# Re-planned chunk schedule for the FFN down projection: new fast-pair groups and some low parts made by DMA

A Trainium2 kernel in raw Bass, reviewed for correctness before it was run.

## The reference

~~~python
import math
import jax
import jax.numpy as jnp
from jax import lax
import numpy as np
D_MODEL = 2048
BATCH = 1
SEQ = 256
DEPTH = 2
N_MIXERS = 2
N_HEADS = 8
HEAD_DIM = 128
V_DIM = 2 * HEAD_DIM
ATTN_WIDTH = N_HEADS * V_DIM
DIFF_QKV_COLS = 2 * N_HEADS * HEAD_DIM * 2 + N_HEADS * V_DIM
SW_GROUPS = ((128, 1), (512, 4), (2048, 16))
N_SW_GROUPS = len(SW_GROUPS)
SW_STEPS = 128
SW_GROUP_COLS = 2 * N_HEADS * HEAD_DIM + N_HEADS * V_DIM
BLOCK = 128
NUM_BUCKETS = 32
MAX_DISTANCE = 2048
D_FF = 5632
CONV_WIDTH = 3
EPS = 1e-6
NEG = -1e30
N_DIFF_LAYERS = (DEPTH + 1) // 2
N_DIL_LAYERS = DEPTH // 2
kernel_name = "hybrid_diffattn_dilated_convffn"
def rmsnorm(x, g):
    xf = x.astype(jnp.float32)
    y = xf * lax.rsqrt(jnp.mean(xf * xf, axis=-1, keepdims=True) + EPS)
    return (y * g.astype(jnp.float32)).astype(x.dtype)
def t5_bucket(dist):
    max_exact = NUM_BUCKETS // 2
    n = jnp.maximum(dist, 0)
    nf = jnp.maximum(n, 1).astype(jnp.float32)
    large = max_exact + (jnp.log(nf / max_exact) / math.log(MAX_DISTANCE / max_exact)
                         * (NUM_BUCKETS - max_exact)).astype(jnp.int32)
    large = jnp.minimum(large, NUM_BUCKETS - 1)
    return jnp.where(n < max_exact, n, large)
def diff_attention(h, w_qkv, q_gain, k_gain, lam, subln_g, w_o, rel_bias, layer_idx):
    B, S, _ = h.shape
    qkv = h @ w_qkv
    nqk = 2 * N_HEADS * HEAD_DIM
    q, k, v = jnp.split(qkv, [nqk, 2 * nqk], axis=-1)
    q = rmsnorm(q.reshape(B, S, N_HEADS, 2, HEAD_DIM), q_gain)
    k = rmsnorm(k.reshape(B, S, N_HEADS, 2, HEAD_DIM), k_gain)
    v = v.reshape(B, S, N_HEADS, V_DIM)
    lam_init = 0.8 - 0.6 * math.exp(-0.3 * layer_idx)
    lf = lam.astype(jnp.float32)
    lam_full = jnp.exp(jnp.sum(lf[0] * lf[1])) - jnp.exp(jnp.sum(lf[2] * lf[3])) + lam_init
    scale = HEAD_DIM ** -0.5
    nq = S // BLOCK
    q_blocks = q.reshape(B, nq, BLOCK, N_HEADS, 2, HEAD_DIM).transpose(1, 0, 2, 3, 4, 5)
    k_pos = jnp.arange(S)
    def block_fn(args):
        qb, start = args
        q_pos = start + jnp.arange(BLOCK)
        dist = q_pos[:, None] - k_pos[None, :]
        bias = jnp.moveaxis(rel_bias[t5_bucket(dist)], -1, 0).astype(jnp.float32)
        logits = jnp.einsum('bqhme,bkhme->bhmqk', qb, k).astype(jnp.float32) * scale + bias[:, None]
        logits = jnp.where(dist >= 0, logits, NEG)
        p = jax.nn.softmax(logits, axis=-1)
        a = p[:, :, 0] - lam_full * p[:, :, 1]
        return jnp.einsum('bhqk,bkhe->bqhe', a.astype(v.dtype), v)
    o = lax.map(block_fn, (q_blocks, jnp.arange(nq, dtype=jnp.int32) * BLOCK))
    o = o.transpose(1, 0, 2, 3, 4).reshape(B, S, N_HEADS, V_DIM)
    o = rmsnorm(o, subln_g) * (1.0 - lam_init)
    return o.reshape(B, S, ATTN_WIDTH) @ w_o
def dilated_attention(h, w_qkv, q_gain, k_gain, w_o, rel_bias):
    B, S, _ = h.shape
    qkv = (h @ w_qkv).reshape(B, S, N_SW_GROUPS, SW_GROUP_COLS)
    nqk = N_HEADS * HEAD_DIM
    scale = HEAD_DIM ** -0.5
    a_idx = jnp.arange(BLOCK)
    b_idx = jnp.arange(2 * BLOCK)
    dist_sub = a_idx[:, None] + BLOCK - b_idx[None, :]
    in_window = (dist_sub >= 0) & (dist_sub <= SW_STEPS)
    outs, lses = [], []
    for g, (window, dil) in enumerate(SW_GROUPS):
        q, k, v = jnp.split(qkv[:, :, g], [nqk, 2 * nqk], axis=-1)
        q = rmsnorm(q.reshape(B, S, N_HEADS, HEAD_DIM), q_gain[g])
        k = rmsnorm(k.reshape(B, S, N_HEADS, HEAD_DIM), k_gain[g])
        v = v.reshape(B, S, N_HEADS, V_DIM)
        L = S // dil
        nb = -(-L // BLOCK)
        Lp = nb * BLOCK
        def to_blocks(t):
            e = t.shape[-1]
            t = t.reshape(B, L, dil, N_HEADS, e)
            t = jnp.pad(t, ((0, 0), (0, Lp - L), (0, 0), (0, 0), (0, 0)))
            return t.reshape(B, nb, BLOCK, dil, N_HEADS, e)
        def with_prev(t):
            prev = jnp.pad(t[:, :-1], ((0, 0), (1, 0), (0, 0), (0, 0), (0, 0), (0, 0)))
            return jnp.concatenate([prev, t], axis=2)
        qb = to_blocks(q)
        kk = with_prev(to_blocks(k))
        vv = with_prev(to_blocks(v))
        bias = jnp.moveaxis(rel_bias[t5_bucket(dist_sub * dil)], -1, 0).astype(jnp.float32)
        key_valid = (jnp.arange(nb)[:, None] * BLOCK - BLOCK + b_idx[None, :]) >= 0
        mask = in_window[None] & key_valid[:, None, :]
        logits = jnp.einsum('bnqrhe,bnkrhe->bnrhqk', qb, kk).astype(jnp.float32) * scale + bias
        logits = jnp.where(mask[None, :, None, None], logits, NEG)
        m = jnp.max(logits, axis=-1, keepdims=True)
        p = jnp.exp(logits - m)
        l = jnp.sum(p, axis=-1, keepdims=True)
        o = jnp.einsum('bnrhqk,bnkrhe->bnqrhe', (p / l).astype(v.dtype), vv)
        lse = (m + jnp.log(l))[..., 0]
        o = o.reshape(B, Lp, dil, N_HEADS, V_DIM)[:, :L].reshape(B, S, N_HEADS, V_DIM)
        lse = lse.transpose(0, 1, 4, 2, 3).reshape(B, Lp, dil, N_HEADS)[:, :L].reshape(B, S, N_HEADS)
        outs.append(o)
        lses.append(lse)
    alpha = jax.nn.softmax(jnp.stack(lses, axis=0), axis=0)
    o = alpha[0][..., None] * outs[0] + alpha[1][..., None] * outs[1] + alpha[2][..., None] * outs[2]
    return o.astype(h.dtype).reshape(B, S, ATTN_WIDTH) @ w_o
def conv_ffn(h, w_up, conv_w, conv_b, w_down):
    u = h @ w_up
    c = u.shape[-1]
    u = lax.conv_general_dilated(u, conv_w[:, None, :].astype(u.dtype), window_strides=(1,),
                                 padding=[(CONV_WIDTH - 1, 0)],
                                 dimension_numbers=('NWC', 'WIO', 'NWC'),
                                 feature_group_count=c) + conv_b
    gate, val = jnp.split(u, 2, axis=-1)
    return (jax.nn.silu(gate) * val) @ w_down
def setup_inputs(seed: int = 0) -> dict:
    key = jax.random.key(seed)
    ks = jax.random.split(key, 20)
    f32 = jnp.float32
    nrm = lambda k, shape, s: jax.random.normal(k, shape, f32) * s
    gain = lambda k, shape: 1.0 + 0.02 * jax.random.normal(k, shape, f32)
    return {
        "x": jax.random.normal(ks[0], (BATCH, SEQ, D_MODEL), f32),
        "rel_bias": nrm(ks[1], (NUM_BUCKETS, N_HEADS), 0.2),
        "ln_mix": gain(ks[2], (DEPTH, D_MODEL)),
        "ln_ffn": gain(ks[3], (DEPTH, D_MODEL)),
        "a_w_qkv": nrm(ks[4], (N_DIFF_LAYERS, D_MODEL, DIFF_QKV_COLS), D_MODEL ** -0.5),
        "a_q_norm": gain(ks[5], (N_DIFF_LAYERS, HEAD_DIM)),
        "a_k_norm": gain(ks[6], (N_DIFF_LAYERS, HEAD_DIM)),
        "a_lambda": nrm(ks[7], (N_DIFF_LAYERS, 4, HEAD_DIM), 0.1),
        "a_subln": gain(ks[8], (N_DIFF_LAYERS, V_DIM)),
        "a_w_o": nrm(ks[9], (N_DIFF_LAYERS, ATTN_WIDTH, D_MODEL), ATTN_WIDTH ** -0.5),
        "b_w_qkv": nrm(ks[10], (N_DIL_LAYERS, D_MODEL, N_SW_GROUPS * SW_GROUP_COLS), D_MODEL ** -0.5),
        "b_q_norm": gain(ks[11], (N_DIL_LAYERS, N_SW_GROUPS, HEAD_DIM)),
        "b_k_norm": gain(ks[12], (N_DIL_LAYERS, N_SW_GROUPS, HEAD_DIM)),
        "b_w_o": nrm(ks[13], (N_DIL_LAYERS, ATTN_WIDTH, D_MODEL), ATTN_WIDTH ** -0.5),
        "f_w_up": nrm(ks[14], (DEPTH, D_MODEL, 2 * D_FF), D_MODEL ** -0.5),
        "f_conv_w": nrm(ks[15], (DEPTH, CONV_WIDTH, 2 * D_FF), CONV_WIDTH ** -0.5),
        "f_conv_b": nrm(ks[16], (DEPTH, 2 * D_FF), 0.02),
        "f_w_down": nrm(ks[17], (DEPTH, D_FF, D_MODEL), D_FF ** -0.5),
    }
def reference(x, rel_bias, ln_mix, ln_ffn, a_w_qkv, a_q_norm, a_k_norm, a_lambda, a_subln, a_w_o,
              b_w_qkv, b_q_norm, b_k_norm, b_w_o, f_w_up, f_conv_w, f_conv_b, f_w_down):
    h = x
    for i in range(DEPTH):
        y = rmsnorm(h, ln_mix[i])
        j = i // N_MIXERS
        if i % N_MIXERS == 0:
            h = h + diff_attention(y, a_w_qkv[j], a_q_norm[j], a_k_norm[j], a_lambda[j],
                                   a_subln[j], a_w_o[j], rel_bias, i)
        else:
            h = h + dilated_attention(y, b_w_qkv[j], b_q_norm[j], b_k_norm[j], b_w_o[j], rel_bias)
        h = h + conv_ffn(rmsnorm(h, ln_ffn[i]), f_w_up[i], f_conv_w[i], f_conv_b[i], f_w_down[i])
    return h
_drawn_inputs = setup_inputs
def setup_inputs(seed=0):
    import zlib
    import numpy as np
    out = dict(_drawn_inputs(seed))
    spreads = {}
    factors = {'ln_ffn': 3.289,
     'a_q_norm': 3.63,
     'a_k_norm': 4.001,
     'a_subln': 3.91,
     'b_q_norm': 23.109,
     'b_k_norm': 25.391,
     'f_conv_b': 3.319}
    for name, (base, spread) in spreads.items():
        noise = np.random.default_rng([zlib.crc32(name.encode()), seed]).standard_normal(out[name].shape)
        drawn = base * np.exp(spread * noise) if base else spread * noise
        out[name] = jnp.asarray(drawn.astype(out[name].dtype))
    for name, factor in factors.items():
        out[name] = (out[name] * factor).astype(out[name].dtype)
    return out
~~~

## The kernel before

This version passed the check below.

Parts that the change does not touch are left out, as marked.

~~~python
import math
from contextlib import ExitStack
import numpy as np
import concourse.bass as bass
from concourse import mybir
F32 = mybir.dt.float32
F32R = mybir.dt.float32r
I32 = mybir.dt.int32
ALU = mybir.AluOpType
ACT = mybir.ActivationFunctionType
AX = mybir.AxisListType
P = 128
SEQ, D = 256, 2048
M = SEQ // P
KB = D // P
H, HD, VD = 8, 128, 256
F = 5632
FB = F // P
EPS = 1e-6
SCALE = HD ** -0.5
BUCKETS, MAX_DISTANCE = 32, 2048
GROUPS = ((128, 1), (512, 4), (2048, 16))
G = len(GROUPS)
MASKED = -1e30
LAM_INIT = 0.8 - 0.6 * math.exp(-0.3 * 0)
W = 2048
SLOTS = 4
LEAD = 2
TWO = (("std", 0), ("std", 1), ("std", 2), ("std", 3), ("one", 4), ("std", 5), ("sum", 4), ("one", 6), ("sum", 6), ("std", 7))
THREE = (("std", 0), ("std", 1), ("std", 2), ("one", 4), ("std", 3), ("sum", 4), ("one", 5), ("sum", 5), ("one", 6), ("sum", 6),
         ("std", 7))
MIXED = (4, 5, 6)
UP_BY_DMA = (2,)
DOWN_BY_DMA = ()
PAIRS, HALVES = FB // 2, 2
UP_ENTRIES = [THREE if 0 < t < FB // 4 - 1 else TWO for t in range(FB // 4)]
def down_pass(plain, groups):
    order = [("std", j) for j in range(plain)]
    j = plain
    for size in groups:
        order += [("one", j), ("std", j + 1), ("sum", j)] + [("std", j + i) for i in range(2, size)]
        j += size
    order += [("std", i) for i in range(j, PAIRS)]
    assert sorted(j for what, j in order if what != "sum") == list(range(PAIRS))
    return order
DOWN_ENTRIES = [(what, p, j) for p, form in enumerate(((6, (2, 2, 3, 3, 2, 3)), (3, (3, 2, 2, 3, 3, 2, 3)))) for what, j in down_pass(*form)]
B_ENTRIES = tuple(("all", j) for j in range(4)) + THREE
MIX_PAIRS = len(MIXED)
B_ONES = [e for e, (what, j) in enumerate(B_ENTRIES) if what == "one"]
B_SUMS = [e for e, (what, j) in enumerate(B_ENTRIES) if what == "sum"]
A_ENTRIES = tuple(("all", j) for j in range(4)) + (
    ("std", 0), ("std", 1), ("std", 2), ("one", 4), ("std", 3), ("one", 5), ("sum", 4), ("sum", 5), ("one", 6), ("sum", 6),
    ("std", 7))
OUT_IN_HALVES = tuple(("left", j) for j in range(8)) + tuple(("right", j) for j in range(8))
OUT_IN_QUARTERS = (tuple(("left", j) for j in range(6)) + (("third", 0), ("third", 1), ("third", 2), ("left", 6), ("left", 7), ("third", 3))
                   + tuple(("fourth", i) for i in range(4)))
A_PAIRS = H // 2
A_ONES = [e for e, (what, j) in enumerate(A_ENTRIES) if what == "one"]
A_SUMS = [A_ENTRIES.index(("sum", A_ENTRIES[e][1])) for e in A_ONES]
A_PAIR, B_HEAD, OUT, UP_BLOCKS, DOWN = len(A_ENTRIES), len(B_ENTRIES), 16, FB // 4, len(DOWN_ENTRIES)
UP_FIRST = [sum(len(e) for e in UP_ENTRIES[:t]) for t in range(UP_BLOCKS + 1)]
UP_ALL = [entry for entries in UP_ENTRIES for entry in entries]
A0 = 0
AO0 = A0 + A_PAIRS * A_PAIR
UP0 = (AO0 + OUT, 0)
DN0 = (UP0[0] + len(UP_ALL), 0)
B0 = DN0[0] + DOWN
BO0 = B0 + H * B_HEAD
UP0 = (UP0[0], BO0 + OUT)
DN0 = (DN0[0], UP0[1] + len(UP_ALL))
END = DN0[1] + DOWN
def up_entry(c):
    for first, end in zip(UP0, DN0):
        if first <= c < end:
            return c - first
    return None
def down_entry(c):
    for first in DN0:
        if first <= c < first + DOWN:
            return c - first
    return None
def kind(c):
    if down_entry(c) is not None:
        return DOWN_ENTRIES[down_entry(c)][0]
    if A0 <= c < AO0:
        return A_ENTRIES[(c - A0) % A_PAIR][0]
    if B0 <= c < BO0:
        return B_ENTRIES[(c - B0) % B_HEAD][0]
    e = up_entry(c)
    return "std" if e is None else UP_ALL[e][0]
def by_dma(c):
    if up_entry(c) is not None:
        t = max(t for t in range(UP_BLOCKS) if UP_FIRST[t] <= up_entry(c))
        return UP_ENTRIES[t] is THREE and up_entry(c) - UP_FIRST[t] in UP_BY_DMA
    return down_entry(c) in DOWN_BY_DMA
def loads_of(c):
    if c == A0:
        return 0
    if A0 <= c < AO0:
        return {"all": 1, "sum": 0}.get(kind(c), 4)
    if B0 <= c < BO0:
        return {"all": 3, "sum": 0}.get(kind(c), 6)
    if up_entry(c) is not None or down_entry(c) is not None:
        return 0 if kind(c) == "sum" else 2
    return 1
def landed(c):
    return 16 * sum(loads_of(i) for i in range(c % SLOTS, c + 1, SLOTS))
def lows(c):
    return sum(not by_dma(i) for i in range(c + 1))
def sums(c):
    return sum(kind(i) == "sum" for i in range(c + 1))
DMA_LOWS = [c for c in range(END) if by_dma(c)]
DOWN_FAST = [e for e, (what, p, j) in enumerate(DOWN_ENTRIES) if what == "one"]
DOWN_LAST_ONE = [max(e for e in DOWN_FAST if DOWN_ENTRIES[e][1] == p) for p in range(HALVES)]
DOWN_END = [max(e for e, entry in enumerate(DOWN_ENTRIES) if entry[1] == p) for p in range(HALVES)]
H_BLOCKS = 2 * UP_BLOCKS
def h_block(e):
    what, p, j = DOWN_ENTRIES[e]
    return UP_BLOCKS * p + j // 2
def h_slot(b):
    return 4 * b if b < 2 else 8 + 4 * (b % 2)
BLOCK_FIRST = [min(e for e in range(DOWN) if h_block(e) == b) for b in range(H_BLOCKS)]
BLOCK_LAST = [max(e for e in range(DOWN) if h_block(e) == b) for b in range(H_BLOCKS)]
SPLIT_AT = [None] * 3 + [5] + [BLOCK_LAST[b - 2] + 4 for b in range(4, H_BLOCKS)]
G_MIX, G_FFN, G_AQ, G_AK, G_BQ, G_BK, G_SUB = 0, 32, 64, 65, 66, 69, 72
GAINS = 74
ROW = 384
A_STEPS = (2, 3, 5, 6, 8)
A_LAST_STEPS = (2, 3, 5, 6, 7)
A_BETWEEN = (True, True, False, False, False)
A_LAST_BETWEEN = (True, True, False, True, False)
B_STEPS = (2, 3, 5, 6)
B_LAST_STEPS = (1, 2, 4, 5)
MAGIC = 0x5F3759DF
NEWTON = 3
WARM, KEEP_WARM = 11, 6
def bucket_of(dist):
    exact = BUCKETS // 2
    n = max(dist, 0)
    if n < exact:
        return n
    return min(exact + int(math.log(n / exact) / math.log(MAX_DISTANCE / exact) * (BUCKETS - exact)), BUCKETS - 1)
def shape_tables():
    onehot = np.zeros((BUCKETS + 1, ROW), np.float32)
    for i in range(ROW):
        onehot[bucket_of(SEQ - 1 - i), i] = 1.0
    onehot[BUCKETS, SEQ:] = MASKED
    dist = P + np.arange(P)[:, None] - np.arange(SEQ)[None, :]
    masks = np.zeros((P, G, SEQ), np.float32)
    for g, (_, dil) in enumerate(GROUPS):
        masks[:, g][(dist < 0) | (dist % dil != 0) | (dist > P * dil)] = MASKED
    return {"identity": np.eye(P, dtype=np.float32), "onehot": onehot, "masks": masks}
class Chain:
    def __init__(self, engine, sem):
        self.engine, self.sem, self.n = engine, sem, 0
    def step(self, instruction):
        instruction.then_inc(self.sem, 1)
        self.n += 1
    def settle(self):
        self.engine.wait_ge(self.sem, self.n)
def trunk(nc, x, rel_bias, ln_mix, ln_ffn, a_w_qkv, a_q_norm, a_k_norm, a_lambda, a_subln, a_w_o,
          b_w_qkv, b_q_norm, b_k_norm, b_w_o, f_w_up, f_conv_w, f_conv_b, f_w_down,
          identity, onehot, masks, out):
    bias_rows = nc.dram_tensor("bias_rows", (H, ROW), F32)
    bias_wide = nc.dram_tensor("bias_wide", (P, H, ROW), F32)
    with ExitStack() as ctx:
        def sb(name, shape, dt=F32):
            return ctx.enter_context(nc.sbuf_tensor(name, shape, dt))
        def sem(name):
            return ctx.enter_context(nc.semaphore(name))
        w_raw = sb("w_raw", [P, SLOTS, W])
        w_hi = sb("w_hi", [P, SLOTS, W], F32R)
        w_lo = sb("w_lo", [P, SLOTS, W], F32R)
        xT = sb("xT", [P, KB, 2, SEQ], F32R)
        mixT = sb("mixT", [P, 4, MIX_PAIRS, 2, P], F32R)
        resid = sb("resid", [P, M, D])
        ident = sb("ident", [P, P])
        gains = sb("gains", [P, GAINS])
        conv = sb("conv", [P, 2, 4, 2 * FB])
        sub_g = sb("sub_g", [P, 2])
        nlam = sb("nlam", [P, 1])
        small = sb("small", [P, 160])
        psum = ctx.enter_context(nc.psum_tensor("psum", [P, 8, 512], F32))
        phase = sb("phase", [P, 14848])
        def part(at, *dims):
            n = int(np.prod(dims))
            assert at + n <= 14848
            v = phase[:, at:at + n]
            if len(dims) == 2:
                v = v.rearrange("p (a b) -> p a b", b=dims[1])
            if len(dims) == 3:
                v = v.rearrange("p (a b c) -> p a b c", b=dims[1], c=dims[2])
            return v
        squared = part(0, M, D)
        a_raw = part(0, 2 * M, 512)
        a_lg = part(0, 1536)
        a_qT = part(2048, 4, SEQ)
        a_kT = part(3072, 4, SEQ)
        a_sq = part(2048, 2 * M, 512)
        a_v = part(4096, 2, M, 512)
        a_a = part(6144, 768)
        a_aT = part(6912, 6, P)
        a_o = part(7680, 4, VD)
        a_bias = part(8704, H, SEQ)
        a_oT = part(10752, KB, SEQ)
        b_raw = part(0, G * M, 512)
        b_qT = part(3072, G, SEQ)
        b_kT = part(3840, G, SEQ)
        b_v = part(4608, G * M, VD)
        b_lg = part(6144, 1152)
        b_pT = part(7296, 9, P)
        b_sq = part(7296, G * M, 256)
        b_bias = part(8960, G, SEQ)
        b_mask = part(9728, G, SEQ)
        b_row = part(10496, SEQ)
        b_oT = part(10752, KB, SEQ)
        hT = part(0, FB, SEQ)
        u = part(11264, 2 * M, 512)
        x_f32 = part(11264, 2 * MIX_PAIRS, SEQ)
        mix_f32 = part(12800, 4, MIX_PAIRS, P)
        c_gate = part(13312, 4, SEQ)
        h_mix = part(13312, MIX_PAIRS, 4, P)
        t_lam = part(5120, 4, HD)
        t_prod = part(5632, 2, HD)
        t_warm = part(5888, 2 * P)
        t_onehot = part(6144, ROW)
        t_rows = part(6528, ROW)
        t_rel = part(6912, H)
        t_gain = part(7040, P)
        t_conv = part(7168, 8, P)
        ssp = small[:, 0:8]
        r_ss, r_r, r_t = small[:, 8:10], small[:, 10:12], small[:, 12:14]
        n_ss, n_r, n_t = small[:, 16:28], small[:, 28:40], small[:, 40:52]
        mx, nmx = small[:, 52:56], small[:, 56:60]
        den, rden, rneg = small[:, 60:64], small[:, 64:68], small[:, 68:70]
        q_ss, q_r, q_t = small[:, 96:112], small[:, 112:128], small[:, 128:144]
        o_ss, o_r, o_t = small[:, 144:148], small[:, 148:152], small[:, 152:156]
        a_mx, a_nmx, a_den, a_rden, a_rneg = (small[:, at:at + n] for at, n in (
            (16, 8), (24, 8), (32, 8), (40, 8), (48, 4)))
        lam_s, lam_e = small[:, 76:78], small[:, 78:80]
        x_in = [sem(f"x_in{q}") for q in range(4)]
        (
            ident_in, onehot_in, rel_in, lam_in, gain_in, small_gain_in, conv_in
        ) = (sem(n) for n in (
            "ident_in", "onehot_in", "rel_in", "lam_in", "gain_in", "small_gain_in",
            "conv_in"))
# ... lines 247 to 320 left out
        def _(sp):
# ... lines 322 to 396 left out
            def load_ffn(layer):
# ... lines 398 to 400 left out
                c = DN0[layer]
                for e, (what, p, j) in enumerate(DOWN_ENTRIES):
                    if what == "sum":
                        continue
# ... lines 405 to 476 left out
        def _(act):
# ... lines 478 to 484 left out
            def split_up(c):
# ... lines 486 to 490 left out
                act.wait_ge(used, c - SLOTS + 1)
                cols = slice(512 if kind(c) == "one" else 0, W)
                nc.scalar.activation(w_hi[:, slot, cols], w_raw[:, slot, cols], ACT.Copy).then_inc(hi_ready, 1)
                if by_dma(c):
                    nc.scalar.activation(w_lo[:, slot, :], w_raw[:, slot, :], ACT.Copy, scale=-1.0).then_inc(lo_negated, 1)
            def split_b(c):
# ... lines 497 to 501 left out
                act.wait_ge(used, c - SLOTS + 1)
                cols = slice(512 if kind(c) == "one" else 0, W)
                nc.scalar.activation(w_hi[:, slot, cols], w_raw[:, slot, cols], ACT.Copy).then_inc(hi_ready, 1)
            def split_piece(c, i):
# ... lines 506 to 698 left out
            def up_block(layer, n, c, t):
                first, last = t == 0, t == UP_BLOCKS - 1
                tg, odd = UP_BLOCKS * layer + t, t % 2
                end = c + len(UP_ENTRIES[t])
                ones = [e for e, (what, j) in enumerate(UP_ENTRIES[t]) if what == "one"]
                if first:
                    split_up(c + 2)
# ... lines 706 to 747 left out
            def down(layer, c, n):
# ... lines 749 to 754 left out
                for e in range(4, DOWN + 2):
# ... lines 756 to 761 left out
                    if c + e < END:
                        split_up(c + e)
                    for f, one in enumerate(DOWN_FAST):
                        if e == (one if f == 0 else one - 1):
                            h_mix_high(layer, f)
                    for p in range(HALVES):
                        if DOWN_END[p] == e:
                            down_take_p1(layer, p)
# ... lines 770 to 880 left out
        def _(dve):
# ... lines 882 to 889 left out
            def split_up(c):
# ... lines 891 to 893 left out
                dve.wait_ge(hi_ready, c + 1)
                cols = slice(512 if kind(c) == "one" else 0, W)
                nc.vector.tensor_tensor(w_lo[:, slot, cols], w_raw[:, slot, cols], w_hi[:, slot, cols],
                                        ALU.subtract).then_inc(lo_ready, 1)
            def split_b(c):
                slot = c % SLOTS
                dve.wait_ge(hi_ready, c + 1)
                cols = slice(512 if kind(c) == "one" else 0, W)
                nc.vector.tensor_tensor(w_lo[:, slot, cols], w_raw[:, slot, cols], w_hi[:, slot, cols],
                                        ALU.subtract).then_inc(lo_ready, 1)
# ... lines 904 to 1095 left out
            def a_pair(c, p, odd):
                for e in range(A_PAIR):
# ... lines 1098 to 1120 left out
                    elif e < A_PAIR - 2:
                        if p > 0 and e == 0:
                            split_b(c + LEAD)
                        if p > 0 or e > 2:
                            split_ahead(c, e, AO0)
                    for one, to in zip(A_ONES[1:], A_SUMS[1:]):
                        if e + LEAD + 2 == one:
                            add_weights(c + one, c + to)
                    if p == 0:
                        if e == 4:
# ... lines 1131 to 1211 left out
            def up_block(layer, n, c, t):
# ... lines 1213 to 1215 left out
                pairs = [(c + e, c + UP_ENTRIES[t].index(("sum", j))) for e, (what, j) in enumerate(UP_ENTRIES[t])
                         if what == "one"]
                if first:
                    split_up(c + 2)
# ... lines 1220 to 1269 left out
            def mix_h(layer, f):
                what, p, j = DOWN_ENTRIES[DOWN_FAST[f]]
                a11, a12, a21, a22 = (hT[:, 2 * j + k, P * m:P * (m + 1)] for m in range(M) for k in range(2))
                s1, s2, s3, s4 = (h_mix[:, f % MIX_PAIRS, i, :] for i in range(4))
# ... lines 1274 to 1286 left out
            def down_combine(layer, p):
                p1, p6, p7, p5 = (psum[:, down_bank(layer, 1 - p) + i, :] for i in range(4))
                dve.wait_ge(down_p1, HALVES * layer + p + 1)
                chunk_used(dve, DN0[layer] + DOWN_LAST_ONE[p] + 2)
                chain.step(nc.vector.tensor_tensor(u[:, 1, :], p6, u[:, 0, :], ALU.add))
# ... lines 1292 to 1296 left out
            def add_combined(layer, p):
                chain.settle()
                dve.wait_ge(down_combined, HALVES * layer + p + 1)
                for i in range(2 * M):
                    q = 2 * p + i // M
# ... lines 1302 to 1305 left out
            def down(layer, c):
# ... lines 1307 to 1311 left out
                for e in range(4, DOWN + 2):
                    for p in range(HALVES):
                        if DOWN_LAST_ONE[p] + 6 == e:
                            down_combine(layer, p)
# ... lines 1316 to 1322 left out
                    if e + 1 == DOWN_FAST[0]:
                        add_weights(c + e + 1, c + e + 3)
                        mix_h(layer, 0)
                    for f, one in enumerate(DOWN_FAST):
                        if one - 2 == e and f > 0:
                            mix_h(layer, f)
                        if one == e:
                            h_mix_low(layer, f)
                    for p in range(HALVES):
                        if DOWN_LAST_ONE[p] + 6 == e:
                            add_combined(layer, p)
# ... lines 1334 to 1348 left out
            def add_half(layer, p):
                dve.wait_ge(down_quarter, HALVES * layer + p + 1)
                add_quarter(2 * p, (down_bank(layer, p), down_bank(layer, p) + 1))
                chunk_used(dve, DN0[layer] + DOWN_END[p])
# ... lines 1353 to 1442 left out
            def b_head(c, h, odd):
                for e in range(B_HEAD):
# ... lines 1445 to 1450 left out
                    split_ahead(c, e, BO0)
                    for one, to in zip(B_ONES[1:], B_SUMS[1:]):
                        if e + LEAD + 3 == one:
                            b_add_weights(c + one, c + to)
                    if is_turn(h, 0):
                        begin(2, G_MIX + KB, e)
# ... lines 1457 to 1513 left out
        def _(pe):
# ... lines 1515 to 1616 left out
            def a_entry_of(c, e, p, odd):
# ... lines 1618 to 1636 left out
                else:
                    i = MIXED.index(j)
                    mix = [mixT[:, s, i, :, :] for s in range(4)]
                    (fast_one if what == "one" else fast_sum)(c, x, mix, own, other, i == 0, i == len(MIXED) - 1,
                                                              high_made, low_made)
            def a_pair(c, p, odd):
# ... lines 1643 to 1709 left out
            SQUARE = ((0, 0, 1), (0, 1, 2), (1, 0, 0), (1, 1, 3))
# ... lines 1711 to 1758 left out
            def up_entry_of(c, t, tg, e, own, other):
# ... lines 1760 to 1769 left out
                else:
                    i = MIXED.index(j)
                    mix = [mixT[:, s, i, :, :] for s in range(4)]
                    (fast_one if what == "one" else fast_sum)(c, x, mix, own, other, i == 0, i == len(MIXED) - 1,
                                                              high_made, low_made)
            def turn_u(layer, odd, tg):
# ... lines 1776 to 1783 left out
            def up_block(layer, n, c, t):
                tg, odd = UP_BLOCKS * layer + t, t % 2
                at_least(pe, p6_out, tg)
                for e, (what, j) in enumerate(UP_ENTRIES[t]):
                    if t == 0:
                        pe.wait_ge(xT_lo, KB * n + max(8, 2 * j + 2))
                    if j == MIXED[0] and what == "one":
                        if t == 0:
                            pe.wait_ge(xT_lo, KB * (n + 1))
# ... lines 1793 to 1802 left out
            def down(layer, c):
                last = UP_BLOCKS * (layer + 1)
                for e, (what, p, j) in enumerate(DOWN_ENTRIES):
                    own, other = down_bank(layer, p), down_bank(layer, 1 - p)
                    slot = h_slot(h_block(e)) + 2 * (j % 2)
# ... lines 1808 to 1812 left out
                    if e == DOWN_END[0] + 1:
                        pe.wait_ge(down_combined, HALVES * layer + 1)
                    if layer == 0 and e == DOWN_END[1]:
                        pe.wait_ge(down_combined, HALVES)
                        transpose_resid(2, 0)
                        transpose_resid(2, 1)
# ... lines 1819 to 1832 left out
                    else:
                        f = DOWN_FAST.index(e if what == "one" else e - 2)
                        begun = f == 0 or DOWN_ENTRIES[DOWN_FAST[f - 1]][1] != p
                        ended = DOWN_FAST[f] == DOWN_LAST_ONE[p]
                        mix = [mixT[:, s, f % MIX_PAIRS, :, :] for s in range(4)]
                        if what == "one":
                            pe.wait_ge(h_mix_lo, mixes_made(layer, f))
                            if begun and p == 0:
# ... lines 1841 to 1899 left out
            def b_entry_of(c, e, h, odd):
# ... lines 1901 to 1917 left out
                else:
# ... lines 1919 to 1922 left out
                    begun, ended = i == 0, i == len(MIXED) - 1
                    if what == "one":
                        fast_one(c, x, mix, own, other, begun, ended, high_made, low_made, first_free if begun else None)
                    else:
# ... lines 1927 to 1994 left out
INPUTS = ["x", "rel_bias", "ln_mix", "ln_ffn", "a_w_qkv", "a_q_norm", "a_k_norm", "a_lambda", "a_subln", "a_w_o",
          "b_w_qkv", "b_q_norm", "b_k_norm", "b_w_o", "f_w_up", "f_conv_w", "f_conv_b", "f_w_down"]
def kernel(**inputs):
# ... lines 1998 to 2002 left out
    given = {n: nc.dram_tensor(f"in_{n}", a.shape, mybir.dt.from_np(a.dtype), kind="ExternalInput").ap()
             for n, a in arrays.items()}
    out = nc.dram_tensor("out", (1, SEQ, D), F32, kind="ExternalOutput").ap()
# ... lines 2006 to 2009 left out
~~~

## The change

The down projection streams its weight chunks through four slots and handles some pairs with a cheaper "one"/"sum" scheme. The change raises the number of fast pairs from six to seven in the first half and from seven to eight in the second. It also moves the low-part split of the plain chunk after every second "one" from the Vector engine to the DMA path that the up projection already uses. The group layout becomes a named table, `DOWN_GROUPS`, and every derived index follows from it.

~~~diff
--- before.py
+++ after.py
@@ -30,9 +30,9 @@
 THREE = (("std", 0), ("std", 1), ("std", 2), ("one", 4), ("std", 3), ("sum", 4), ("one", 5), ("sum", 5), ("one", 6), ("sum", 6),
          ("std", 7))
 MIXED = (4, 5, 6)
 UP_BY_DMA = (2,)
-DOWN_BY_DMA = ()
+DOWN_GROUPS = ((4, (2, 3, 2, 3, 2, 3, 2)), (2, (2, 3, 2, 3, 2, 3, 2, 2)))
 PAIRS, HALVES = FB // 2, 2
 UP_ENTRIES = [THREE if 0 < t < FB // 4 - 1 else TWO for t in range(FB // 4)]
 def down_pass(plain, groups):
     order = [("std", j) for j in range(plain)]
@@ -42,9 +42,11 @@
         j += size
     order += [("std", i) for i in range(j, PAIRS)]
     assert sorted(j for what, j in order if what != "sum") == list(range(PAIRS))
     return order
-DOWN_ENTRIES = [(what, p, j) for p, form in enumerate(((6, (2, 2, 3, 3, 2, 3)), (3, (3, 2, 2, 3, 3, 2, 3)))) for what, j in down_pass(*form)]
+DOWN_ENTRIES = [(what, p, j) for p, form in enumerate(DOWN_GROUPS) for what, j in down_pass(*form)]
+DOWN_BY_DMA = tuple(e + 1 for p in range(HALVES) for i, e in enumerate(
+    e for e, (what, q, j) in enumerate(DOWN_ENTRIES) if (what, q) == ("one", p)) if i % 2 == 1)
 B_ENTRIES = tuple(("all", j) for j in range(4)) + THREE
 MIX_PAIRS = len(MIXED)
 B_ONES = [e for e, (what, j) in enumerate(B_ENTRIES) if what == "one"]
 B_SUMS = [e for e, (what, j) in enumerate(B_ENTRIES) if what == "sum"]
~~~

## The check

The check is the build for the chip, then a run in the instruction-level simulator with its race detector on. The run must end, and the outputs must be finite and agree with the reference within bounds. The ways it can end:

A. it passes
B. a data race: two accesses to the same memory (SBUF, PSUM or DRAM) that nothing orders, a PSUM bank conflict among them
C. a semaphore race: a wait that different increments can meet, or an increment or clear that is not ordered with a wait and can change what the wait sees
D. deadlock or hang: instructions wait on each other for ever, whether the build finds the cycle, the simulator stops, or the run times out
E. NaN or inf turns up in an output or on the way
F. wrong values: finite, but they differ from the reference by more than the check allows
G. a read of memory that was never written or still holds another tile's data, or an access out of bounds
H. the build refuses the kernel: no space, an operand or instruction that the hardware rules do not allow, or a check of the builder such as low-precision accumulation
I. the chip stops the program with an error

## The review, before the run

**New tables.** `PAIRS` is 22.
- Half 0 is 4 plain + 17 grouped + 1 plain, with 7 sums, giving 29 entries. Half 1 is 2 + 19 + 1 with 8 sums, giving 30. The assert in `down_pass` holds.
- `DOWN` goes from 57 to 59.
- `DOWN_FAST` = 4, 7, 11, 14, 18, 21, 25, 31, 34, 38, 41, 45, 48, 52, 55.
- `DOWN_LAST_ONE` = [25, 55] and `DOWN_END` = [28, 58].
- In the old table `DOWN_FAST[0]` was 6, `DOWN_LAST_ONE` was [23, 52] and `DOWN_END` was [27, 56].

**DMA lows.** `DOWN_BY_DMA` = 8, 15, 22, 35, 42, 49, 56. All are "std" chunks, so the full-width negated copy in ACT's `split_up` suits them. `lows`, `DMA_LOWS` and `landed` are derived from `by_dma` and `kind`. The SP code that guards reuse of `w_raw` is not shown, so this keeps some doubt, but chunk 8 is the first one affected.

**Activation blocks.** From block 4 on, block b reuses the `xT` slot of block b-2 and is split at `BLOCK_LAST[b - 2] + 4`. A "sum" comes two entries after its "one", so `BLOCK_LAST[b-2]` always precedes `BLOCK_FIRST[b]`. One of the tightest late cases is block 21: split at 58, first used at 56. Slot reuse needs only chunk 54, so there is no cycle. The largest `SPLIT_AT` is 58, inside the loop.

**Combine of half 0.** PE waits for `down_combined` at entry 29, and DVE combines at trip 31. DVE trips 29 and 30 need at most chunk 26 used, and the combine needs chunk 27. PE has finished 28, so this is safe.

**Start of DVE's `down`.** This is the least trustworthy place. The loop is `for e in range(4, DOWN + 2)`. The first fast pair is prepared only by `if e + 1 == DOWN_FAST[0]:`, which calls `add_weights(c + e + 1, c + e + 3)` and `mix_h(layer, 0)`.
- Before, the condition held at e = 5. Now it needs e = 3, which the loop never visits.
- The other `mix_h` call is guarded by `f > 0`, so nothing shown makes mix 0. The hidden lines before the loop cannot make it either, or the old version would have made it twice.
- The consumers still run. ACT calls `h_mix_high(layer, 0)` at e = 4, because f = 0 uses `one` itself. DVE reaches `one == e` at e = 4 and calls `h_mix_low(layer, 0)`.
- DVE's low part needs ACT's high part, and ACT's high part needs DVE's mix. `mix_h(layer, 1)` would run at e = 5, behind the blocked `h_mix_low`, so no later increment can release ACT.
- PE then stops at entry 4 on `pe.wait_ge(h_mix_lo, mixes_made(layer, f))`. The summed weights for entry 6 are missing too.
- The bodies of `h_mix_high` and `h_mix_low` are hidden. A cross-engine hand-off in raw Bass that passed the race detector must be ordered somehow, most likely by these waits.

**End of the same loop.** `DOWN_LAST_ONE[p] + 6 == e` selects `down_combine` and `add_combined`. For half 1 it was 58, the last trip of range(4, 59). Now it is 61, while range(4, 61) ends at 60. Half 1 is therefore never combined. In layer 0, PE at entry 58 runs `pe.wait_ge(down_combined, HALVES)`, which would stay at 1. That is a second, independent hang.

**What runs before.** `A0`, `AO0`, `UP0[0]` and `DN0[0]` do not move, so everything up to layer 0's down projection executes as in the passing version. The first DMA low is chunk 8, which ACT does not reach when it blocks at trip 4. No race or wrong value should surface earlier. SBUF and PSUM shapes do not change.

Chances: A 2%, B 3%, C 1%, D 90%, E 0.5%, F 1.5%, G 1%, H 0.5%, I 0.5%.

Forecast: D

## The result

The version deadlocked.

~~~text
DeadlockException: Deadlock detected!
simulate(): machine quiescent with 14 timeline(s) still parked — deadlock:
  core 0 I-14234: parked on SemWait { wait: SyncWait { sync_type: semaphore, id: 220, ant_name: Some("h_mix_lo"), wait_mode: sem_ge_imm, wait_value: Some(1), wait_reg: None }, receive_overhead_ns: 12 }
  core 0 I-1737: parked on SemWait { wait: SyncWait { sync_type: semaphore, id: 135, ant_name: Some("w_lo_negated"), wait_mode: sem_ge_imm, wait_value: Some(10), wait_reg: None }, receive_overhead_ns: 8 }
  core 0 I-3009: parked on SemWait { wait: SyncWait { sync_type: semaphore, id: 218, ant_name: Some("h_mixed"), wait_mode: sem_ge_imm, wait_value: Some(1), wait_reg: None }, receive_overhead_ns: 8 }
  core 0 I-3011: parked on DeviceAcquire { device: Engine { engine: Activation, component: WAIT_STAGE }, role: OTHER, parts: DeviceParts { mask: 65535, mode: 0 } }
  core 0 I-3013: parked on DeviceAcquire { device: Engine { engine: Activation, component: WAIT_STAGE }, role: OTHER, parts: DeviceParts { mask: 65535, mode: 0 } }
  core 0 I-572: parked on SemWait { wait: SyncWait { sync_type: semaphore, id: 132, ant_name: Some("w_lo_ready"), wait_mode: sem_ge_imm, wait_value: Some(193), wait_reg: None }, receive_overhead_ns: 0 }
  core 0 I-6695: parked on SemWait { wait: SyncWait { sync_type: semaphore, id: 219, ant_name: Some("h_mix_hi"), wait_mode: sem_ge_imm, wait_value: Some(1), wait_reg: None }, receive_overhead_ns: 7 }
  core 0 I-6697: parked on DeviceAcquire { device: Engine { engine: DVE, component: WAIT_STAGE }, role: OTHER, parts: DeviceParts { mask: 65535, mode: 0 } }
  core 0 I-6699: parked on DeviceAcquire { device: Engine { engine: DVE, component: WAIT_STAGE }, role: OTHER, parts: DeviceParts { mask: 65535, mode: 0 } }
  core 0 I-6701: parked on DeviceAcquire { device: Engine { engine: DVE, component: WAIT_STAGE }, role: OTHER, parts: DeviceParts { mask: 65535, mode: 0 } }
  core 0 I-6702: parked on DeviceAcquire { device: Engine { engine: DVE, component: WAIT_STAGE }, role: OTHER, parts: DeviceParts { mask: 65535, mode: 0 } }
  core 0 I-6704: parked on DeviceAcquire { device: Engine { engine: DVE, component: WAIT_STAGE }, role: OTHER, parts: DeviceParts { mask: 65535, mode: 0 } }
  core 0 I-6706: parked on DeviceAcquire { device: Engine { engine: DVE, component: WAIT_STAGE }, role: OTHER, parts: DeviceParts { mask: 65535, mode: 0 } }
  core 0 I-6708: parked on DeviceAcquire { device: Engine { engine: DVE, component: WAIT_STAGE }, role: OTHER, parts: DeviceParts { mask: 65535, mode: 0 } }
  Core 0: DVE waits for ACT, ACT waits for DVE.
[cut]
~~~

## The repair

A later version passed the same check. Against the failing version:

~~~diff
--- before.py
+++ after.py
@@ -25,19 +25,19 @@
 LAM_INIT = 0.8 - 0.6 * math.exp(-0.3 * 0)
 W = 2048
 SLOTS = 4
 LEAD = 2
 TWO = (("std", 0), ("std", 1), ("std", 2), ("std", 3), ("one", 4), ("std", 5), ("sum", 4), ("one", 6), ("sum", 6), ("std", 7))
 THREE = (("std", 0), ("std", 1), ("std", 2), ("one", 4), ("std", 3), ("sum", 4), ("one", 5), ("sum", 5), ("one", 6), ("sum", 6),
          ("std", 7))
 MIXED = (4, 5, 6)
 UP_BY_DMA = (2,)
-DOWN_GROUPS = ((4, (2, 3, 2, 3, 2, 3, 2)), (2, (2, 3, 2, 3, 2, 3, 2, 2)))
+DOWN_GROUPS = ((5, (2, 3, 2, 2, 2, 2, 3)), (3, (2, 3, 2, 2, 2, 2, 2, 3)))
 PAIRS, HALVES = FB // 2, 2
 UP_ENTRIES = [THREE if 0 < t < FB // 4 - 1 else TWO for t in range(FB // 4)]
 def down_pass(plain, groups):
     order = [("std", j) for j in range(plain)]
     j = plain
     for size in groups:
         order += [("one", j), ("std", j + 1), ("sum", j)] + [("std", j + i) for i in range(2, size)]
         j += size
     order += [("std", i) for i in range(j, PAIRS)]
~~~

## Why

**The fault.** The new `DOWN_GROUPS` puts the first fast pair of the down projection at entry 4. Half 0 starts with four plain chunks (entries 0 to 3), so `DOWN_FAST[0]` falls from 6 to 4. DVE's `down` cannot serve a first pair there. Its loop is `for e in range(4, DOWN + 2):`, and the only printed place that prepares pair 0 is this one:

`if e + 1 == DOWN_FAST[0]:`
`add_weights(c + e + 1, c + e + 3)`
`mix_h(layer, 0)`

The test held at e = 5 before. It now needs e = 3, and the loop starts at 4. The other call of `mix_h` carries `f > 0`. So the build emits neither mix 0 nor the summed weights for the first "one" and "sum", and no builder check notices.

**Order of events, layer 0.**
- ACT, trip 4: `if e == (one if f == 0 else one - 1):` is true for f = 0, so it calls `h_mix_high(layer, 0)`. I-3009, parked on `h_mixed` >= 1, fits this. I-3011 and I-3013 are held behind it in the Activation engine.
- DVE, trip 4: the preparing test is false, then `if one == e:` is true and it calls `h_mix_low(layer, 0)`. I-6695, parked on `h_mix_hi` >= 1, fits this, with I-6697 and others held behind it.
- The next mix on DVE is `mix_h(layer, 1)` at trip 5, because `DOWN_FAST[1]` is 7. It stands after the blocked wait in DVE's program order.
- PE, entry 4: `pe.wait_ge(h_mix_lo, mixes_made(layer, f))`. I-14234 waits for `h_mix_lo` >= 1.

The holder of ACT's wait is therefore a mix that was never emitted for pair 0, and the next one stands behind DVE's own wait for ACT. That gives the tool's last line: "DVE waits for ACT, ACT waits for DVE."

**The other two waits are followers.** Layer 0's up projection holds nine `THREE` blocks, each with one DMA low. The tenth DMA low is thus down entry 8, beyond ACT's trip 4, and it fits `w_lo_negated` >= 10. `DN0[0]` is 195, and `lows(201)` is 202 - 9 = 193. That fits `w_lo_ready` >= 193 as a wait for entry 6, the first "sum". The lines that issue these two waits are not printed.

**A second break in the same loop.** The new `DOWN_LAST_ONE[1]` is 55. `DOWN_LAST_ONE[p] + 6 == e` then needs e = 61, while the range ends at 60, so half 1 gets no `down_combine` and no `add_combined`. The run stopped before reaching this, so its effect is not run.

**The repair.** It changes only `DOWN_GROUPS`.
- Five leading plain chunks give `DOWN_FAST[0]` = 5, so the test holds at e = 4, the first trip. Mix 0 and its summed weights are emitted again.
- In half 1 the last "one" moves to 54. 54 + 6 = 60 is the last trip, so the combine is emitted too.

`DOWN` stays 59, with seven and eight fast pairs. `DOWN_BY_DMA` keeps its rule and still yields seven entries (9, 16, 22, 36, 43, 49, 55; 22 and 49 are unchanged), so making those lows by DMA was not the fault.

This cures the hang: the missing instructions exist again. It does not widen the loop. Both ends now sit exactly on its limits, and no printed line guards them. Preparing pair 0 before the loop might also allow a first pair at entry 4; this was not run, and the tests for `h_mix_high` and `h_mix_low` would still begin at e = 4.

**Not settled.** The bodies of `mix_h`, `h_mix_high` and `h_mix_low` are not printed. That they raise and await `h_mixed` and `h_mix_hi` is read from the message and the engines held.

## On a chip

It would hang on a chip as well: the increment that ACT needs is missing or stands behind DVE's own wait, and nothing else in the printed code can release either engine. This rests on the code and on the Trainium skill, "Debugging Trainium Hangs", which names an unsatisfiable set of semaphore waits as a cause of kernel hangs.

## The review in hindsight

The forecast was right. The deciding step put the new number into the old condition and compared it with the loop's range: "Now it needs e = 3, which the loop never visits." It then checked that the consumers had not vanished along with the producer. ACT still calls `h_mix_high(layer, 0)` at trip 4 and DVE still calls `h_mix_low(layer, 0)`, while "`mix_h(layer, 1)` would run at e = 5, behind the blocked `h_mix_low`". That is the two-engine cycle the tool reported, and PE's wait on `h_mix_lo` appears in the message as well.

The hand-off between ACT and DVE was inferred from hidden bodies, and the review said so. Its remark that ACT would not reach chunk 8 agrees with the parked `w_lo_negated` wait for the tenth DMA low.

The second finding, that half 1 is never combined, could not show in a run that stopped earlier. The arithmetic holds, and the repair moves that last "one" to 54 too.

## What to carry to other kernels

When a schedule table changes, recompute every index derived from it and put it into each equality test inside a loop, such as `e + 1 == DOWN_FAST[0]`, then check that the value lies in the loop's range at both ends. In raw Bass, as here, a test that never holds emits nothing and raises no build error; the consumers, placed by other tests, still wait. Look especially where producer and consumer are placed by different offsets from the same table entry.
